# A change to a kernel

A Trainium2 kernel in raw Bass. Each change is traced through the code before it is run; then its result is given, and at the end why.

## The inputs

From the reference program:

~~~python
D_MODEL = 2048
BATCH = 1
SEQ = 256
DEPTH = 1
CHUNK = 64
N_META = 16
LEAD_PAD = CHUNK - N_META
Q_BLOCK = 128
MIX_WIDTH = D_MODEL
RET_WIDTH = MIX_WIDTH // 2
MLA_WIDTH = MIX_WIDTH - RET_WIDTH
RET_HEADS = 8
RET_HEAD_DIM = RET_WIDTH // RET_HEADS
MLA_HEADS = 8
MLA_V_DIM = MLA_WIDTH // MLA_HEADS
MLA_NOPE_DIM = 128
MLA_ROPE_DIM = 64
Q_LORA = 512
KV_LORA = 256
MLA_QK_DIM = MLA_NOPE_DIM + MLA_ROPE_DIM
D_FF = 4 * D_MODEL
ROPE_BASE = 10000.0
EPS = 1e-6
IN_SIZES = [RET_WIDTH, RET_WIDTH, RET_WIDTH, RET_WIDTH, Q_LORA, KV_LORA, MLA_ROPE_DIM]
IN_WIDTH = int(sum(IN_SIZES))
IN_SPLITS = [int(v) for v in np.cumsum(IN_SIZES)[:-1]]
kernel_name = "hymba_retention_mla_streaming_block"
_drawn_inputs = setup_inputs
def setup_inputs(seed: int = 0) -> dict:
    key = jax.random.key(seed)
    ks = jax.random.split(key, 16)
    f32 = jnp.float32
    def w(k, shape, fan_in):
        return jax.random.normal(k, shape, f32) * (fan_in ** -0.5)
    def gain(k, shape):
        return 1.0 + 0.02 * jax.random.normal(k, shape, f32)
    return {
        "x": jax.random.normal(ks[0], (BATCH, SEQ, D_MODEL), f32),
        "meta_tokens": jax.random.normal(ks[1], (N_META, D_MODEL), f32),
        "norm_mix_g": gain(ks[2], (DEPTH, D_MODEL)),
        "w_in": w(ks[3], (DEPTH, D_MODEL, IN_WIDTH), D_MODEL),
        "ret_out_g": gain(ks[4], (DEPTH, RET_WIDTH)),
        "q_norm_g": gain(ks[5], (DEPTH, Q_LORA)),
        "w_uq": w(ks[6], (DEPTH, Q_LORA, MLA_HEADS * MLA_QK_DIM), Q_LORA),
        "kv_norm_g": gain(ks[7], (DEPTH, KV_LORA)),
        "w_uk": w(ks[8], (DEPTH, KV_LORA, MLA_HEADS * MLA_NOPE_DIM), KV_LORA),
        "w_uv": w(ks[9], (DEPTH, KV_LORA, MLA_HEADS * MLA_V_DIM), KV_LORA),
        "mla_out_g": gain(ks[10], (DEPTH, MLA_WIDTH)),
        "w_o": w(ks[11], (DEPTH, MIX_WIDTH, D_MODEL), MIX_WIDTH),
        "norm_mlp_g": gain(ks[12], (DEPTH, D_MODEL)),
        "w_up": w(ks[13], (DEPTH, D_MODEL, D_FF), D_MODEL),
        "w_down": w(ks[14], (DEPTH, D_FF, D_MODEL), D_FF),
        "final_norm_g": gain(ks[15], (D_MODEL,)),
    }
def setup_inputs(seed=0):
    import zlib
    import numpy as np
    out = dict(_drawn_inputs(seed))
    spreads = {}
    factors = {'ret_out_g': 8.0,
     'q_norm_g': 4.841,
     'kv_norm_g': 3.386,
     'mla_out_g': 4.997,
     'norm_mlp_g': 3.66,
     'final_norm_g': 2.751}
    for name, (base, spread) in spreads.items():
        noise = np.random.default_rng([zlib.crc32(name.encode()), seed]).standard_normal(out[name].shape)
        drawn = base * np.exp(spread * noise) if base else spread * noise
        out[name] = __import__('jax').numpy.asarray(drawn.astype(out[name].dtype))
    for name, factor in factors.items():
        out[name] = (out[name] * factor).astype(out[name].dtype)
    return out
~~~

## The kernel

This version passes the check below. Parts that the changes do not touch are left out, as marked.

~~~python
from contextlib import ExitStack
import numpy as np
import concourse.bass as bass
from concourse import mybir
F32 = mybir.dt.float32
F32R = mybir.dt.float32r
ALU = mybir.AluOpType
ACT = mybir.ActivationFunctionType
AX = mybir.AxisListType
P = 128
D = 2048
FRAMES = 256
META = 16
TOK = META + FRAMES
CHUNK = 64
HEADS = 8
HD = 128
NOPE, ROPE = 128, 64
QL, KVL = 512, 256
DFF = 8192
EPS = 1e-6
KT = D // P
W = KT * P
RAWS = 4
C_KV, C_CQ, C_KR, C_HEAD0 = 0, 2, 6, 7
C_HEAD = C_HEAD0 + 3
C_GATE7 = C_HEAD + 4 * (HEADS - 1)
C_WO = C_GATE7 + 1
C_MLP = C_WO + KT
HALF_F = DFF // P // 2
# ... lines 31 to 41 stand in the diff
STORES = (0, 5, 10, 14, KT)
POOL_SCALED = (4, 9, 12, 13)
SIDE_Q, SIDE_R, SIDE_K, SIDE_V, SIDE_END = 0, 512, 1024, 1280, 1536
# ... lines 45 to 48 left out
G_END = 70
# ... lines 50 to 66 stand in the diff
    with ctx:
        sem = {n: ctx.enter_context(nc.semaphore(n)) for n in EVENTS}
# ... lines 69 to 73 left out
        def place(name, shape, dt=F32):
            t = nc.alloc_sbuf_tensor_at(name, [P] + shape, dt, offset=here[0])
            size = 4
            for n in shape:
                size *= n
            here[0] += (size + 31) // 32 * 32
            return t
# ... lines 81 to 83 left out
        xs = place("xs", [KT, 2 * TOK], F32R)
        hid_at = here[0]
# ... lines 86 to 92 stand in the diff
        sum_sq = place("sum_sq", [FRAMES])
        rstd = place("rstd", [FRAMES])
# ... lines 95 to 97 left out
        t2 = place("t2", [FRAMES])
# ... lines 99 to 101 left out
        cq = place("cq", [QL // P, FRAMES])
        cqs = place("cqs", [QL // P, 2 * FRAMES], F32R)
# ... lines 104 to 115 left out
        side_hi = place("side_hi", [SIDE_V], F32R)
        zk = place("zk", [TOK])
        swk = place("swk", [TOK])
        zq = place("zq", [FRAMES])
        swq = place("swq", [FRAMES])
        rq = place("rq", [FRAMES])
# ... lines 122 to 129 stand in the diff
        kn = place("kn", [TOK])
        pt_f = place("pt_f", [3, P])
        probs = place("probs", [SCORES])
        gate_z = place("gate_z", [FRAMES])
# ... lines 134 to 152 left out
        side_lo = place("side_lo", [SIDE_V], F32R)
        ret_s = place("ret_s", [640])
        q_rstd = place("q_rstd", [FRAMES])
        cen = place("cen", [FRAMES])
        gate = place("gate", [FRAMES])
# ... lines 158 to 161 left out
        acc = [bank(f"acc{i}") for i in range(2)]
        ps_qn, ps_qr, ps_kn, ps_v, ps_x, ps_y = (bank(n) for n in ("ps_qn", "ps_qr", "ps_kn", "ps_v", "ps_x", "ps_y"))
# ... lines 164 to 181 left out
        def _(sp):
            def load(src, c, more=0):
                if c >= RAWS:
                    sp.wait_ge(sem["lo_ready"], 2 * (c - RAWS) + 2 + 2 * more)
# ... lines 186 to 205 left out
            sp.wait_ge(sem["gate"], HEADS)
            sp.wait_ge(sem["gate_exp"], HEADS)
            sp.wait_ge(sem["ret_v"], 2 * HEADS)
            sp.dma_start(res[:], x_frames).then_inc(sem["x_back"], 16)
# ... lines 210 to 219 left out
            for a, b in zip(STORES, STORES[1:]):
                on_pool = sum(k < b for k in POOL_SCALED)
                sp.wait_ge(sem["fin_out"], b - on_pool)
                sp.wait_ge(sem["fin_pool"], on_pool)
                sp.dma_start(out[:, a:b, :], res[:, a:b, :]).then_inc(sem["stored"], 16)
            sp.wait_ge(sem["stored"], 16 * (len(STORES) - 1))
        @block.tensor
# ... lines 227 to 234 stand in the diff
                        pe.wait_ge(sem["lo_ready"], 2 * c + n // 8 + 1 + 2 * more)
                    if n == 0 and first and b >= 2:
                        pe.wait_ge(sem["acc_read"], b - 1 + bmore)
                    if ready is not None:
# ... lines 239 to 254 stand in the diff
                return lambda k: steps[k]() if k in steps else None
            def narrow(c, more=0, ready=None):
                a = acc[c % 2][:, 0:TOK]
                for k in range(KT):
                    if k % 8 == 0:
                        pe.wait_ge(sem["lo_ready"], 2 * c + k // 8 + 1 + 2 * more)
                    if k == 0 and c >= 2:
                        pe.wait_ge(sem["acc_read"], c - 1 + more)
                    if ready is not None:
                        ready(k)
                    wh = hi[c % 2][:, k * P:k * P + P]
                    wl = lo[c % 2][:, k * P:k * P + P]
# ... lines 267 to 270 left out
                        m.then_inc(sem["chunk_used"], 1)
            def mla_project(h, first=False):
# ... lines 273 to 277 left out
                pe.wait_ge(sem["side_lo"], h + 1)
                for (o, col, done) in ((ps_qn, SIDE_Q, sem["qn_ps"]), (ps_qr, SIDE_R, sem["qr_ps"])):
# ... lines 280 to 291 stand in the diff
                    wl = side_lo[:, SIDE_K + k * P:SIDE_K + (k + 1) * P]
                    mm(ps_kn[:, 0:TOK], wl, ckvs[:, k, 0:TOK], k == 0, False)
                    mm(ps_kn[:, 0:TOK], wh, ckvs[:, k, TOK:], False, False)
                    m = mm(ps_kn[:, 0:TOK], wh, ckvs[:, k, 0:TOK], False, k == KVL // P - 1)
                m.then_inc(sem["kn_ps"], 1)
# ... lines 297 to 300 left out
                m.then_inc(sem["v_ps"], 1)
            def mla_scores(h):
                pe.wait_ge(sem["qn_ready"], h + 1)
                pe.wait_ge(sem["kn_ready"], h + 1)
                pe.wait_ge(sem["qr_ready"], h + 1)
# ... lines 306 to 311 left out
                pe.wait_ge(sem["v_ready"], 2 * h + 2)
# ... lines 313 to 316 left out
            def mla_values(h):
                pe.wait_ge(sem["pt_f"], h + 1)
                pe.wait_ge(sem["pt_m"], h + 1)
                mm(ps_qn[:, 0:FRAMES], v_sb[:, 1, :], pt_f[:, 0:2, :].rearrange("p a t -> p (a t)"), True, False)
                mm(ps_qn[:, P:FRAMES], v_sb[:, 2, :], pt_f[:, 2, :], False, False)
                mm(ps_qn[:, 0:FRAMES], v_sb[:, 0, :], pt_m[:], False, True).then_inc(sem["mla_o_ps"], 1)
# ... lines 323 to 325 left out
                pe.wait_ge(sem["acc_read"], C_HEAD + 4 * g)
# ... lines 327 to 340 left out
            def ret_var(g):
                pe.wait_ge(sem["ret_sq"], g + 1)
                mm(ps_y[:, 0:FRAMES], ones, sq[:]).then_inc(sem["var_ps"], 1)
            def x_parts(k):
# ... lines 345 to 373 stand in the diff
                mla_turn(h)
# ... lines 375 to 379 left out
                head(i + 1, i)
# ... lines 381 to 394 stand in the diff
                    ret_var(HEADS - 1)
                if tile < HEADS:
# ... lines 397 to 403 stand in the diff
                for j in range(4):
                    wo_block(C_WO + j, 4 * i)
            for half in range(2):
                c0, b0 = C_MLP + half * C_HALF, C_MLP + half * B_HALF
# ... lines 408 to 417 stand in the diff
                with pe.Fori(1, HALF_F // 4) as i:
                    for j in range(4):
                        up(j, 4 * i)
                cd, bd = c0 + HALF_F, b0 + HALF_F
                def down(n, more=0, bmore=0, guard=False):
# ... lines 423 to 429 stand in the diff
                down(1)
# ... lines 431 to 437 stand in the diff
        @block.scalar
        def _(act):
            def copy(o, i):
                return act.activation(o, i, ACT.Copy)
            def split_hi(c, part, more=0):
                if c < 0 or c >= C_END:
                    return
                if c == 0 and part == 0:
                    act.wait_ge(sem["first_half"], 16)
                elif part == 0 or c == 0:
                    act.wait_ge(raw_landed[c % RAWS], 16 * (c // RAWS + 1) + 4 * more)
# ... lines 449 to 465 stand in the diff
                act.wait_ge(sem["side_landed"], 16 * h + 16)
                copy(side_hi[:], side[:, 0:SIDE_V]).then_inc(sem["side_hi"], 1)
            act.wait_ge(sem["meta_pad"], 2)
# ... lines 469 to 473 left out
                act.activation(xs[:, k, 0:TOK], x_in[:, k, :], ACT.Identity, scale=gain(G_MIX + k)).then_inc(sem["x_hi"], 1)
# ... lines 475 to 481 left out
            for c in range(2):
                split_hi(c + 2, 0)
                split_hi(c + 2, 1)
# ... lines 485 to 491 stand in the diff
                               scale=gain(G_Q + k)).then_inc(sem["cq_hi"], 1)
# ... lines 493 to 505 left out
            act.wait_ge(sem["chunk_used"], 2 * C_KR + 2)
            copy(zk[:], acc[C_KR % 2][:, 0:TOK]).then_inc(sem["acc_read"], 1)
            split_hi(8, 1)
# ... lines 509 to 516 stand in the diff
            def k_block(h, c, more):
                split_hi(c + 2, 0, more)
                act.wait_ge(sem["chunk_used"], 2 * c + 2 + 2 * more)
# ... lines 520 to 522 left out
                copy(swk[64:128, :], a[0:64, 0:TOK]).then_inc(sem["acc_read"], 1)
                split_hi(c + 2, 1, more)
            def v_block(h, c, more):
# ... lines 526 to 535 stand in the diff
            def mla_exp(h):
                for n, (c0, keys) in enumerate(((0, Q0K), (Q0K, Q1K))):
# ... lines 538 to 556 left out
                act.activation(z[:], ps_y[:, 0:FRAMES], ACT.Sqrt, bias=eps, scale=1.0 / HD).then_inc(sem["ret_sd"], 1)
# ... lines 558 to 567 stand in the diff
            act.wait_ge(sem["v_ps"], 1)
            side_load(1)
            v_block(0, C_HEAD0 + 2, 0)
            mla_turned(0)
            mla_square(0)
# ... lines 573 to 583 stand in the diff
                    ret_decay(h)
                if not last:
                    act.wait_ge(sem["v_ps"], h + 1)
# ... lines 587 to 596 left out
            with act.Fori(1, HEADS - 2) as i:
# ... lines 598 to 604 stand in the diff
# ... lines 605 to 608 left out
                act.activation(hid[:, HEADS + k, 0:FRAMES], mla_o[:, k, :], ACT.Identity,
                               scale=gain(G_MLA + k)).then_inc(sem["mla_hi"], 1)
            split_hi(C_GATE7 + 2, 0)
# ... lines 612 to 629 stand in the diff
            with act.Fori(0, KT // 4) as i:
# ... lines 631 to 662 stand in the diff
                                       scale=gain(G_FIN + n)).then_inc(sem["fin_g"], 1)
# ... lines 664 to 668 left out
            act.wait_ge(sem["fin_ps"], 1)
            act.activation(z[:], ps_x[:, 0:FRAMES], ACT.Sqrt, bias=eps, scale=1.0 / D).then_inc(sem["fin_sd"], 1)
        @block.vector
        def _(dve):
            def tt(o, a, b, op):
                return dve.tensor_tensor(o, a, b, op)
            def split_lo(c, part, more=0):
                if c >= C_END:
                    return
# ... lines 678 to 686 stand in the diff
                                         in1=xs[:, k, 0:TOK].bitcast(F32), op0=ALU.mult,
                                         op1=ALU.subtract).then_inc(sem["x_lo"], 1)
# ... lines 689 to 702 left out
                dve.wait_ge(sem["chunk_used"], 2 * c + 2)
                dve.tensor_copy(ckv[:, c, :], acc[c % 2][:, 0:TOK]).then_inc(sem["acc_read"], 1)
            dve.wait_ge(sem["kv_sq"], 1)
            tt(kv_sq[:, 0, :], kv_sq[:, 0, :], kv_sq[:, 1, :], ALU.add).then_inc(sem["kv_sum"], 1)
            def side_rest(h):
                dve.wait_ge(sem["side_hi"], h + 1)
# ... lines 709 to 715 stand in the diff
# ... lines 716 to 726 left out
            dve.reciprocal(rstdx[:], rx_sd[:]).then_inc(sem["rstdx"], 1)
            dve.wait_ge(sem["rstdx"], 1)
# ... lines 729 to 748 left out
            dve.wait_ge(sem["acc_read"], C_KR + 1)
# ... lines 750 to 762 left out
            tt(q_rstd[:], cq_var[:], rstdx[:, META:], ALU.mult).then_inc(sem["stat"], 1)
# ... lines 764 to 772 stand in the diff
                tt(swq[:], swq[:], sin_r[:, META:], ALU.mult).then_inc(sem["rq_sin"], 1)
# ... lines 774 to 778 left out
                dve.wait_ge(sem["acc_read"], c + 1 + m)
# ... lines 780 to 784 left out
            def v_norm(h, c, m):
                split_lo(c + 2, 0, m)
                dve.wait_ge(sem["chunk_used"], 2 * c + 2 + 2 * m)
# ... lines 788 to 801 stand in the diff
                tt(qr[0:ROPE, :], qr[0:ROPE, :], qr_v[0:ROPE, :], ALU.add).then_inc(sem["qr_ready"], 1)
# ... lines 803 to 836 left out
            def ret_norm(g):
# ... lines 838 to 842 left out
                dve.wait_ge(sem["gate"], g + 1)
                dve.scalar_tensor_tensor(out=cen[:], in0=r[:], scalar=gain(G_RET + g), in1=gate[:], op0=ALU.mult,
                                         op1=ALU.mult).then_inc(sem["ret_a"], 1)
# ... lines 846 to 861 stand in the diff
# ... lines 862 to 866 left out
# ... lines 867 to 877 stand in the diff
# ... lines 878 to 900 left out
            for k in range(POOL_TILE):
# ... lines 902 to 908 stand in the diff
            dve.wait_ge(sem["gate_exp"], HEADS)
            dve.wait_ge(sem["ret_sd"], HEADS)
            dve.scalar_tensor_tensor(out=gate[:], in0=gate[:], scalar=1.0, in1=z[:], op0=ALU.add,
                                     op1=ALU.mult).then_inc(sem["gate_den"], 1)
            dve.wait_ge(sem["gate_den"], HEADS)
# ... lines 914 to 916 left out
            dve.wait_ge(sem["gate"], HEADS)
# ... lines 918 to 921 left out
# ... lines 922 to 953 stand in the diff
                for j in range(4):
                    up(j, j, root=half == 0 and j == 0)
# ... lines 956 to 958 left out
                cd, bd = c0 + HALF_F, b0 + HALF_F
                def down(n, j0, m=0, ahead=True):
                    c = cd + 2 * j0
                    if ahead:
# ... lines 963 to 974 stand in the diff
                    for j in range(2):
                        down(2 * i + j, j, 4 * i)
                down(KT - 2, 0, 4 * (KT // 2 - 1), True)
                down(KT - 1, 1, 4 * (KT // 2 - 1), half == 0)
            dve.wait_ge(sem["fin_sd"], 1)
            dve.reciprocal(rstd[:], z[:]).then_inc(sem["fin_rstd"], 1)
            dve.wait_ge(sem["fin_rstd"], 1)
            dve.wait_ge(sem["fin_g"], KT)
            for k in range(KT):
                if k not in POOL_SCALED:
                    tt(res[:, k, :], res[:, k, :], rstd[:], ALU.mult).then_inc(sem["fin_out"], 1)
        @block.gpsimd
        def _(pool):
            def tt(o, a, b, op):
                return pool.tensor_tensor(o, a, b, op)
            pool.memset(v_sb[:, 0, :], 0.0).then_inc(sem["meta_pad"], 1)
            pool.memset(pt_m[:], 0.0).then_inc(sem["meta_pad"], 1)
            pool.memset(ret_s[:, FRAMES + P:], 0.0).then_inc(sem["meta_pad"], 1)
            pool.memset(sum_sq[:], 0.0).then_inc(sem["meta_pad"], 1)
# ... lines 994 to 1004 left out
                pool.wait_ge(sem["acc_read"], c + 1 + m)
                tt(rq[:], zq[:], cos_r[:, META:], ALU.mult).then_inc(sem["rq_cos"], 1)
            def k_cos(h, c, m):
                pool.wait_ge(sem["acc_read"], c + 1 + m)
                tt(rk[:], zk[:], cos_r, ALU.mult).then_inc(sem["rk_cos"], 1)
            def qr_cos(h):
                pool.wait_ge(sem["qr_raw"], h + 1)
                tt(qr[0:ROPE, :], qr_z[0:ROPE, :], cos_q, ALU.mult).then_inc(sem["qr_u"], 1)
# ... lines 1013 to 1021 stand in the diff
            pool.wait_ge(sem["cq_lo"], QL // P)
            pool.memset(ret_v[:, 0, :], 0.0).then_inc(sem["meta_pad"], 1)
# ... lines 1024 to 1027 left out
            k_cos(0, C_HEAD0 + 1, 0)
            pool.wait_ge(sem["meta_pad"], 5)
# ... lines 1030 to 1036 stand in the diff
                k_cos(h, c + 2, m)
                mla_sum(h)
            g = HEADS - 1
# ... lines 1040 to 1076 stand in the diff
                tt(res[:, k, :], res[:, k, :], rstd[:], ALU.mult).then_inc(sem["fin_pool"], 1)
# ... lines 1078 to 1117 left out
def kernel(x, meta_tokens, norm_mix_g, w_in, ret_out_g, q_norm_g, w_uq, kv_norm_g, w_uk, w_uv, mla_out_g, w_o,
# ... lines 1119 to 1126 left out
    order = [blocks(wckv), blocks(wcq), blocks(np.concatenate([wkr, swapped(wkr)], 1)), bq[0:1], bk[0:1], bv[0:1]]
# ... lines 1128 to 1139 left out
    half = DFF // 2
    down = a(w_down)[0].reshape(2, DOWN_PER_BLOCK, D, D)
    down = np.stack([np.stack([blocks(down[i, j]) for j in range(DOWN_PER_BLOCK)], 1) for i in range(2)])
    down = down.reshape(-1, P, W)
    frames = rows(a(x)[0].T)
# ... lines 1145 to 1158 left out
~~~

## The check

Each version is built for the chip and then run in the instruction-level simulator with its race detector on. The run must end, and the outputs must be finite and agree with the reference within bounds. A version can fail by a data race, a semaphore race, a deadlock, NaN or inf, wrong values, a read of memory that it has not written, or a refusal by the build. The simulator fills memory that was never written with NaN and refuses most reads of bytes that still belong to an earlier tile. The race detector takes semaphore waits and drains, with what follows from them, as order. Queue order serves between TensorE's matmuls and transposes, except in the row-tile case below; on another engine it does not order a compute instruction's write after an earlier compute instruction's read, whatever the distance. It also counts as data races, when nothing orders them, two engines on one PSUM bank and 32-partition quadrant, reads included; two matmuls from different row tiles of one tiling mode into one bank and quadrant; and two Pool instructions in which different Q7 cores both read or both write the same 16 partitions, the cores being counted from each operand's start partition. A wait on an engine's compute instruction covers its earlier compute instructions. Most reads of SBUF or PSUM bytes last written under another tensor's name are refused, padding included.

## Change 1, to the kernel above

~~~diff
--- before.py
+++ after.py
@@ -31,11 +31,6 @@
 DOWN_PER_BLOCK = HALF_F // KT
 C_HALF = HALF_F + DOWN_PER_BLOCK * KT
 B_HALF = HALF_F + KT
-W_HEAD0 = 4
-W_HEAD = 5
-W_GATE7 = W_HEAD + 2 * (HEADS - 1)
-W_WO = W_GATE7 + 1
-W_MLP = W_WO + KT
 C_END = C_MLP + 2 * C_HALF
 WO_ORDER = [*range(HEADS - 1), *range(HEADS, 2 * HEADS), HEADS - 1]
 POOL_TILE = 4
@@ -50,17 +45,17 @@
 F0, F1 = META, META + P
 Q0K, Q1K = META + P, TOK
 SCORES = Q0K + Q1K
-EVENTS = """hi_ready lo_ready chunk_used acc_read half_b
+EVENTS = """hi_ready lo_ready chunk_used acc_read
 x_hi x_lo meta_pad ssx ss_x_ps ss_q_ps ss_k_ps rx_sd rstdx cq_raw cq_sq cq_sum cq_sd cq_scaled cq_hi cq_lo cq_var kv_var
 kv_raw kv_sq kv_sum kv_sd kv_scaled kv_hi kv_lo kr_raw kr_ready tables stat
-side_hi side_lo qn_ps qr_ps kn_ps v_ps qn_b qr_b qn_raw qn_ready qr_raw qr_ready qr_u kn_ready v_ready
+side_hi side_lo qn_ps qr_ps kn_ps v_ps qn_ready qr_raw qr_ready qr_u kn_ready v_ready
 mla_s_ps mla_s mla_max mla_exp mla_inv mla_p pt_ps pt_m pt_f mla_o_ps mla_o mla_sq mla_ss mla_ss_ps mla_sd
 mla_rstd mla_a mla_a_pool mla_hi mla_lo
 rq_raw rq_sw rq_cos rq_sin rq_ready rk_raw rk_cos rk_sin rk_ready decay ret_s_ps ret_y_ps ret_s ret_v
 ret_o_ps ret_o cen_ps cen ret_sq var_ps ret_sd ret_inv ret_y ret_a ret_hi ret_lo
-gate_raw gate_z gate_exp gate_den gate_inv gate
-x_back wo_res h_ready m_hi m_lo h_sq h_ss h_ss_ps h_sd h_rstd
-up_z up_r up_sq up_hi up_lo dn_res dn_h dn_sq dn_ss fin_ps fin_sd fin_rstd fin_out fin_g fin_pool last_a stored
+gate_raw gate_exp gate_den gate_inv gate
+x_back h_ready m_hi m_lo h_sq h_ss h_ss_ps h_sd h_rstd
+ up_sq up_hi up_lo dn_h dn_sq dn_ss fin_ps fin_sd fin_rstd fin_out fin_g fin_pool stored
 side_landed first_half gains_landed consts_landed table_in""".split()
 def hymba_block(nc, w_in, w_side, w_o, w_up, w_down, x_all, x_frames, gains_in, consts_in, out):
     ctx = ExitStack()
@@ -86,7 +81,6 @@
         hid = place("hid", [HALF_F, 2 * FRAMES], F32R)
         res_at = here[0]
         res = place("res", [KT, FRAMES])
-        half_b = [place(f"half_b{i}", [FRAMES]) for i in range(2)]
         gains = place("gains", [G_END])
         consts = place("consts", [K_END])
         rstdx = place("rstdx", [TOK])
@@ -122,8 +116,6 @@
         assert here[0] <= hid_at + 2 * KT * TOK * 4
         here[0] = res_at
         qn = place("qn", [FRAMES])
-        qn_b = place("qn_b", [FRAMES])
-        qr_b = place("qr_b", [FRAMES])
         qr_z = place("qr_z", [FRAMES])
         qr_v = place("qr_v", [FRAMES])
         qr = place("qr", [FRAMES])
@@ -227,8 +219,8 @@
         def _(pe):
             def mm(o, l, m, start=True, stop=True):
                 return pe.matmul(o, l, m, start=start, stop=stop)
-            def wide(c, b, wide_of, hi_of, more=0, bmore=0, first=True, last=True, order=None, ready=None):
-                a = acc[b % 2]
+            def frames(c, b, lo_of, hi_of, more=0, bmore=0, first=True, last=True, order=None, ready=None):
+                a = acc[b % 2][:, 0:FRAMES]
                 order = order or list(range(KT))
                 for n, k in enumerate(order):
                     if n % 8 == 0:
@@ -239,16 +231,13 @@
                         ready(k)
                     wh = hi[c % 2][:, k * P:k * P + P]
                     wl = lo[c % 2][:, k * P:k * P + P]
-                    end = last and n == KT - 1
-                    if end:
-                        mm(a[:, FRAMES:], wl, hi_of(k), False, False)
-                    m = mm(a[:].rearrange("p (a t) -> p a t", a=2), wh, wide_of(k), first and n == 0, end)
-                    if not end:
-                        m = mm(a[:, FRAMES:], wl, hi_of(k), False, False)
+                    mm(a, wl, hi_of(k), first and n == 0, False)
+                    mm(a, wh, lo_of(k), False, False)
+                    m = mm(a, wh, hi_of(k), False, last and n == KT - 1)
                     if n % 8 == 7:
                         m.then_inc(sem["chunk_used"], 1)
-            def x_wide(k):
-                return xs[:, k, :].rearrange("p (a t) -> p a t", a=2)[:, :, META:]
+            def x_rest(k):
+                return xs[:, k, TOK + META:]
             def x_hi(k):
                 return xs[:, k, META:TOK]
             def inside(steps):
@@ -280,12 +269,9 @@
                     for k in range(QL // P):
                         wh = side_hi[:, col + k * P:col + (k + 1) * P]
                         wl = side_lo[:, col + k * P:col + (k + 1) * P]
-                        end = k == QL // P - 1
-                        if end:
-                            mm(o[:, FRAMES:], wl, cqs[:, k, 0:FRAMES], False, False)
-                        m = mm(o[:], wh, cqs[:, k, :], k == 0, end)
-                        if not end:
-                            mm(o[:, FRAMES:], wl, cqs[:, k, 0:FRAMES], False, False)
+                        mm(o[:, 0:FRAMES], wl, cqs[:, k, 0:FRAMES], k == 0, False)
+                        mm(o[:, 0:FRAMES], wh, cqs[:, k, FRAMES:], False, False)
+                        m = mm(o[:, 0:FRAMES], wh, cqs[:, k, 0:FRAMES], False, k == QL // P - 1)
                     m.then_inc(done, 1)
                 for k in range(KVL // P):
                     wh = side_hi[:, SIDE_K + k * P:SIDE_K + (k + 1) * P]
@@ -345,29 +331,29 @@
                 pe.wait_ge(sem["x_lo"], k + 1)
             narrow(0, ready=x_parts)
             narrow(1)
-            wide(2, 2, x_wide, x_hi)
-            wide(3, 3, x_wide, x_hi)
+            frames(2, 2, x_rest, x_hi)
+            frames(3, 3, x_rest, x_hi)
             pe.wait_ge(sem["consts_landed"], 16)
             pe.wait_ge(sem["ssx"], 5)
             mm(ps_x[:, 0:TOK], ones, x_sq[:, 0, :]).then_inc(sem["ss_x_ps"], 1)
             pe.wait_ge(sem["kv_sum"], 1)
             mm(ps_v[:, 0:TOK], ones, kv_sq[:, 0, :]).then_inc(sem["ss_k_ps"], 1)
-            wide(4, 4, x_wide, x_hi)
-            wide(5, 5, x_wide, x_hi)
+            frames(4, 4, x_rest, x_hi)
+            frames(5, 5, x_rest, x_hi)
             narrow(6)
             pe.wait_ge(sem["cq_sum"], QL // P)
             mm(ps_y[:, 0:FRAMES], ones, cq_ss[:]).then_inc(sem["ss_q_ps"], 1)
-            wide(C_HEAD0, C_HEAD0, x_wide, x_hi)
+            frames(C_HEAD0, C_HEAD0, x_rest, x_hi)
             narrow(C_HEAD0 + 1, ready=inside({5: lambda: mla_project(0, True)}))
             narrow(C_HEAD0 + 2, ready=inside({4: lambda: mla_scores(0)}))
             mla_turn(0)
             def head(h, i, first=False):
                 c = C_HEAD
                 m = 4 * i
-                wide(c, c, x_wide, x_hi, m, m, ready=inside({6: lambda: mla_values(0)}) if first else None)
+                frames(c, c, x_rest, x_hi, m, m, ready=inside({6: lambda: mla_values(0)}) if first else None)
                 mla_project(h)
                 ret_scores(h - 1, first)
-                wide(c + 1, c + 1, x_wide, x_hi, m, m)
+                frames(c + 1, c + 1, x_rest, x_hi, m, m)
                 mla_scores(h)
                 ret_values(h - 1)
                 narrow(c + 2, m)
@@ -381,14 +367,14 @@
             def mla_total():
                 pe.wait_ge(sem["mla_ss"], HEADS)
                 mm(ps_kn[:, 0:FRAMES], ones, sum_sq[:]).then_inc(sem["mla_ss_ps"], 1)
-            wide(C_GATE7, C_GATE7, x_wide, x_hi, ready=inside({
+            frames(C_GATE7, C_GATE7, x_rest, x_hi, ready=inside({
                 3: lambda: ret_scores(HEADS - 1), 7: mla_total, 13: lambda: ret_values(HEADS - 1)}))
-            def hid_wide(k):
-                return hid[:, k, :].rearrange("p (a t) -> p a t", a=2)
+            def hid_rest(k):
+                return hid[:, k, FRAMES:]
             def hid_hi(k):
                 return hid[:, k, 0:FRAMES]
             def wo_block(c, more=0):
-                wide(c, c, lambda k: hid_wide(WO_ORDER[k]), lambda k: hid_hi(WO_ORDER[k]), more, more)
+                frames(c, c, lambda k: hid_rest(WO_ORDER[k]), lambda k: hid_hi(WO_ORDER[k]), more, more)
             def mixed(k):
                 tile = WO_ORDER[k]
                 if tile == 2:
@@ -397,7 +383,7 @@
                     pe.wait_ge(sem["ret_lo"], tile + 1)
                 else:
                     pe.wait_ge(sem["mla_lo"], tile - HEADS + 1)
-            wide(C_WO, C_WO, lambda k: hid_wide(WO_ORDER[k]), lambda k: hid_hi(WO_ORDER[k]), ready=mixed)
+            frames(C_WO, C_WO, lambda k: hid_rest(WO_ORDER[k]), lambda k: hid_hi(WO_ORDER[k]), ready=mixed)
             for j in range(1, 4):
                 wo_block(C_WO + j)
             with pe.Fori(1, KT // 4) as i:
@@ -408,10 +394,10 @@
                 def m_parts(k):
                     pe.wait_ge(sem["m_lo"], k + 1)
                 def up(j, more=0, ready=None):
-                    wide(c0 + j, b0 + j, x_wide, x_hi, more, more, ready=ready)
+                    frames(c0 + j, b0 + j, x_rest, x_hi, more, more, ready=ready)
                 up(0, ready=m_parts if half == 0 else None)
                 if half == 0:
-                    pe.wait_ge(sem["h_ss"], KT)
+                    pe.wait_ge(sem["h_ss"], KT + 1)
                     mm(ps_x[:, 0:FRAMES], ones, sum_sq[:]).then_inc(sem["h_ss_ps"], 1)
                 for j in range(1, 4):
                     up(j)
@@ -423,7 +409,7 @@
                     for part in range(DOWN_PER_BLOCK):
                         def up_parts(k, part=part):
                             pe.wait_ge(sem["up_lo"], half * HALF_F + part * KT + k + 1)
-                        wide(cd + DOWN_PER_BLOCK * n + part, bd + n, lambda k: hid_wide(part * KT + k),
+                        frames(cd + DOWN_PER_BLOCK * n + part, bd + n, lambda k: hid_rest(part * KT + k),
                              lambda k: hid_hi(part * KT + k), more, bmore, first=part == 0,
                              last=part == DOWN_PER_BLOCK - 1, ready=up_parts if guard else None)
                 down(0, guard=True)
@@ -431,7 +417,7 @@
                 with pe.Fori(1, KT // 2) as i:
                     down(0, 4 * i, 2 * i)
                     down(1, 4 * i, 2 * i)
-            pe.wait_ge(sem["dn_ss"], 2 * KT - 1)
+            pe.wait_ge(sem["dn_ss"], 2 * KT + 1)
             mm(ps_x[:, 0:FRAMES], ones, sum_sq[:], True, False)
             pe.wait_ge(sem["dn_sq"], 2 * KT)
             mm(ps_x[:, 0:FRAMES], ones, sq[:], False, True).then_inc(sem["fin_ps"], 1)
@@ -449,17 +435,9 @@
                 if c >= 2:
                     act.wait_ge(sem["chunk_used"], 2 * (c - 2) + part + 1 + 2 * more)
                 copy(halves(hi, c, part), raw_half(c, part)).then_inc(sem["hi_ready"], 1)
-            def b_copy(c, w, more=0):
-                act.wait_ge(sem["chunk_used"], 2 * c + 2 + 2 * more)
-                return copy(half_b[w % 2][:], acc_of[0][:, FRAMES:]).then_inc(sem["half_b"], 1)
-            acc_of = [None]
-            def wide_block(c, b, w, more=0, ahead=True):
-                acc_of[0] = acc[b % 2]
-                if ahead:
-                    split_hi(c + 2, 0, more)
-                b_copy(c, w, more)
-                if ahead:
-                    split_hi(c + 2, 1, more)
+            def split_both(c, more=0):
+                split_hi(c, 0, more)
+                split_hi(c, 1, more)
             def side_load(h):
                 act.dma_start(side[:], w_side[h]).then_inc(sem["side_landed"], 16)
             def side_split(h):
@@ -485,7 +463,7 @@
             act.wait_ge(sem["acc_read"], C_CQ)
             act.activation(kv_sq[:], ckv[:], ACT.Square).then_inc(sem["kv_sq"], 1)
             def cq_block(k):
-                wide_block(C_CQ + k, C_CQ + k, k)
+                split_both(C_CQ + k + 2)
                 act.wait_ge(sem["acc_read"], C_CQ + k + 1)
                 act.activation(cq_sq[:, k, :], cq[:, k, :], ACT.Square).then_inc(sem["cq_sq"], 1)
                 act.activation(cqs[:, k, 0:FRAMES], cq[:, k, :], ACT.Identity,
@@ -509,8 +487,8 @@
             act.wait_ge(sem["cq_var"], 1)
             act.activation(cq_sd[:], cq_var[:], ACT.Sqrt, bias=eps, scale=1.0 / QL).then_inc(sem["cq_sd"], 1)
             side_split(0)
-            def q_block(h, c, w, more):
-                wide_block(c, c, w, more)
+            def q_block(h, c, more):
+                split_both(c + 2, more)
                 act.wait_ge(sem["acc_read"], c + 1 + more)
                 copy(swq[0:64, :], zq[64:128, :]).then_inc(sem["rq_sw"], 1)
                 copy(swq[64:128, :], zq[0:64, :]).then_inc(sem["rq_sw"], 1)
@@ -526,10 +504,6 @@
                 split_hi(c + 2, 0, more)
                 split_hi(c + 2, 1, more)
             def mla_in(h):
-                act.wait_ge(sem["qn_ps"], h + 1)
-                copy(qn_b[:], ps_qn[:, FRAMES:]).then_inc(sem["qn_b"], 1)
-                act.wait_ge(sem["qr_ps"], h + 1)
-                copy(qr_b[:], ps_qr[:, FRAMES:]).then_inc(sem["qr_b"], 1)
                 act.wait_ge(sem["v_ps"], h + 1)
                 copy(v_sb[0:META, 0, :], ps_v[0:META, 0:P]).then_inc(sem["v_ready"], 1)
                 copy(v_sb[:, 1:3, :].rearrange("p a t -> p (a t)"), ps_v[:, P:3 * P]).then_inc(sem["v_ready"], 1)
@@ -558,10 +532,10 @@
             def ret_round(g):
                 act.wait_ge(sem["ret_a"], g + 1)
                 copy(hid[:, g, 0:FRAMES], cen[:]).then_inc(sem["ret_hi"], 1)
-            def gate_exp(g):
-                act.wait_ge(sem["gate_z"], g + 1)
+            def gate_exp(g, c, more):
+                act.wait_ge(sem["acc_read"], c + 1 + more)
                 act.activation(gate[:], gate_z[:], ACT.Exp, scale=-1.0).then_inc(sem["gate_exp"], 1)
-            q_block(0, C_HEAD0, W_HEAD0, 0)
+            q_block(0, C_HEAD0, 0)
             mla_in(0)
             k_block(0, C_HEAD0 + 1, 0)
             mla_exp(0)
@@ -573,11 +547,11 @@
             side_split(1)
             def head(h, i, first=False, last=False):
                 c, m = C_HEAD, 4 * i
-                wide_block(c, c, W_HEAD, m)
+                split_both(c + 2, m)
                 ret_decay(h - 1, first)
                 mla_in(h)
-                gate_exp(h - 1)
-                q_block(h, c + 1, W_HEAD + 1, m)
+                gate_exp(h - 1, c, m)
+                q_block(h, c + 1, m)
                 ret_out(h - 1)
                 mla_exp(h)
                 if last:
@@ -598,7 +572,6 @@
                 head(i + 1, i)
             head(HEADS - 1, HEADS - 2, last=True)
             g = HEADS - 1
-            acc_of[0] = acc[C_GATE7 % 2]
             act.wait_ge(sem["mla_ss_ps"], 1)
             act.activation(rstd[:], ps_kn[:, 0:FRAMES], ACT.Sqrt, bias=eps, scale=1.0 / (HEADS * HD)).then_inc(sem["mla_sd"], 1)
             def mla_round(k):
@@ -612,18 +585,18 @@
             mla_round(0)
             mla_round(1)
             ret_out(g)
-            b_copy(C_GATE7, W_GATE7)
             mla_round(2)
             mla_round(3)
             ret_root(g)
-            gate_exp(g)
+            gate_exp(g, C_GATE7, 0)
             for k in range(4, HEADS):
                 mla_round(k)
             split_hi(C_GATE7 + 2, 1)
             ret_round(g)
             def wo_block(j, j0, more=0):
-                wide_block(C_WO + j0, C_WO + j0, W_WO + j0, more)
+                split_both(C_WO + j0 + 2, more)
                 act.wait_ge(sem["acc_read"], C_WO + j0 + 1 + more)
+                act.wait_ge(sem["h_ss"], j + 1)
                 act.activation(sq[:], res[:, j, :], ACT.Square).then_inc(sem["h_sq"], 1)
                 act.activation(xs[:, j, META:TOK], res[:, j, :], ACT.Identity,
                                scale=gain(G_MLP + j)).then_inc(sem["m_hi"], 1)
@@ -631,32 +604,30 @@
                 for j in range(4):
                     wo_block(4 * i + j, j, 4 * i)
             for half in range(2):
-                c0, b0, w0 = C_MLP + half * C_HALF, C_MLP + half * B_HALF, W_MLP + half * B_HALF
+                c0, b0 = C_MLP + half * C_HALF, C_MLP + half * B_HALF
                 def up(n, j0, more=0, root=False):
-                    wide_block(c0 + j0, b0 + j0, w0 + j0, more)
+                    split_both(c0 + j0 + 2, more)
                     if root:
                         act.wait_ge(sem["h_ss_ps"], 1)
                         act.activation(rstd[:], ps_x[:, 0:FRAMES], ACT.Sqrt, bias=eps, scale=1.0 / D).then_inc(sem["h_sd"], 1)
-                    act.wait_ge(sem["up_r"], n + 1 + half * HALF_F)
+                    act.wait_ge(sem["acc_read"], b0 + j0 + 1 + more)
                     act.activation(sq[:], r[:], ACT.Square).then_inc(sem["up_sq"], 1)
                     act.activation(hid[:, n, 0:FRAMES], r[:], ACT.Square).then_inc(sem["up_hi"], 1)
                 if half == 1:
-                    act.wait_ge(sem["dn_ss"], KT)
+                    act.wait_ge(sem["dn_ss"], KT + 1)
                 for j in range(4):
                     up(j, j, root=half == 0 and j == 0)
                 with act.Fori(1, HALF_F // 4) as i:
                     for j in range(4):
                         up(4 * i + j, j, 4 * i)
-                cd, bd, wd = c0 + HALF_F, b0 + HALF_F, w0 + HALF_F
+                cd, bd = c0 + HALF_F, b0 + HALF_F
                 def down(n, j0, more=0, ahead=True):
                     c = cd + 2 * j0
                     if ahead:
-                        split_hi(c + 2, 0, more)
-                        split_hi(c + 2, 1, more)
-                    wide_block(c + 1, bd + j0, wd + j0, more, ahead)
+                        split_both(c + 2, more)
+                        split_both(c + 3, more)
                     act.wait_ge(sem["acc_read"], bd + n + 1)
-                    if half == 1 and not ahead:
-                        act.wait_ge(sem["dn_ss"], 2 * KT - 1)
+                    act.wait_ge(sem["dn_ss"], n + 1 + half * (KT + 1))
                     act.activation(sq[:], res[:, n, :], ACT.Square).then_inc(sem["dn_sq"], 1)
                     if half == 1:
                         act.activation(res[:, n, :], res[:, n, :], ACT.Identity,
@@ -678,9 +649,9 @@
                 dve.wait_ge(sem["hi_ready"], 2 * c + part + 1 + 2 * more)
                 tt(halves(lo, c, part), raw_half(c, part), halves(hi, c, part).bitcast(F32),
                    ALU.subtract).then_inc(sem["lo_ready"], 1)
-            def sum_ab(o, b, w, wmore=0):
-                dve.wait_ge(sem["half_b"], w + 1 + wmore)
-                return tt(o, acc[b % 2][:, 0:FRAMES], half_b[w % 2][:], ALU.add)
+            def block_done(c, b, more=0):
+                dve.wait_ge(sem["chunk_used"], 2 * c + 2 + 2 * more)
+                return acc[b % 2][:, 0:FRAMES]
             def x_rest(k):
                 dve.wait_ge(sem["x_hi"], k + 1)
                 dve.scalar_tensor_tensor(out=xs[:, k, TOK:], in0=x_in[:, k, :], scalar=gain(G_MIX + k),
@@ -709,7 +680,7 @@
                 tt(side_lo[:], side[:, 0:SIDE_V], side_hi[:].bitcast(F32), ALU.subtract).then_inc(sem["side_lo"], 1)
             def cq_block(k):
                 split_lo(C_CQ + k + 2, 0)
-                sum_ab(cq[:, k, :], C_CQ + k, k).then_inc(sem["acc_read"], 1)
+                dve.tensor_copy(cq[:, k, :], block_done(C_CQ + k, C_CQ + k)).then_inc(sem["acc_read"], 1)
                 split_lo(C_CQ + k + 2, 1)
                 dve.wait_ge(sem["cq_sq"], k + 1)
                 if k == 0:
@@ -764,9 +735,9 @@
             dve.wait_ge(sem["stat"], 5)
             tt(cos_q, cos_q, q_rstd[0:ROPE, :], ALU.mult).then_inc(sem["tables"], 1)
             tt(sin_q, sin_q, q_rstd[ROPE:, :], ALU.mult).then_inc(sem["tables"], 1)
-            def q_sum(h, c, w, m, wm):
+            def q_out(h, c, m):
                 split_lo(c + 2, 0, m)
-                sum_ab(zq[:], c, w, wm).then_inc(sem["acc_read"], 1)
+                dve.tensor_copy(zq[:], block_done(c, c, m)).then_inc(sem["acc_read"], 1)
                 split_lo(c + 2, 1, m)
             def q_rope(h):
                 dve.wait_ge(sem["rq_sw"], 2 * h + 2)
@@ -788,14 +759,12 @@
                 tt(rv[:], acc[c % 2][:, 0:TOK], rstdx[:], ALU.mult).then_inc(sem["acc_read"], 1)
                 split_lo(c + 2, 1, m)
             def mla_in(h):
-                dve.wait_ge(sem["qn_b"], h + 1)
-                tt(qn[:], ps_qn[:, 0:FRAMES], qn_b[:], ALU.add).then_inc(sem["qn_raw"], 1)
-                dve.wait_ge(sem["qr_b"], h + 1)
-                tt(qr_z[:], ps_qr[:, 0:FRAMES], qr_b[:], ALU.add).then_inc(sem["qr_raw"], 1)
+                dve.wait_ge(sem["qn_ps"], h + 1)
+                tt(qn[:], ps_qn[:, 0:FRAMES], q_rstd[:], ALU.mult).then_inc(sem["qn_ready"], 1)
+                dve.wait_ge(sem["qr_ps"], h + 1)
+                dve.tensor_copy(qr_z[:], ps_qr[:, 0:FRAMES]).then_inc(sem["qr_raw"], 1)
                 dve.wait_ge(sem["kn_ps"], h + 1)
                 dve.tensor_copy(kn[:], ps_kn[:, 0:TOK]).then_inc(sem["kn_ready"], 1)
-                dve.wait_ge(sem["qn_raw"], h + 1)
-                tt(qn[:], qn[:], q_rstd[:], ALU.mult).then_inc(sem["qn_ready"], 1)
                 dve.wait_ge(sem["qr_raw"], h + 1)
                 tt(qr_v[0:ROPE, :], qr_z[ROPE:, :], sin_q, ALU.mult).then_inc(sem["qr_u"], 1)
                 dve.wait_ge(sem["qr_u"], 2 * h + 2)
@@ -846,16 +815,16 @@
             def ret_rest(g):
                 dve.wait_ge(sem["ret_hi"], g + 1)
                 tt(hid[:, g, FRAMES:], cen[:], hid[:, g, 0:FRAMES].bitcast(F32), ALU.subtract).then_inc(sem["ret_lo"], 1)
-            def gate_sum(g, c, w, m, wm):
+            def gate_norm(g, c, m):
                 split_lo(c + 2, 0, m)
-                sum_ab(gate_z[:], c, w, wm).then_inc(sem["acc_read"], 1)
+                tt(gate_z[:], block_done(c, c, m), rstdx[:, META:], ALU.mult).then_inc(sem["acc_read"], 1)
                 split_lo(c + 2, 1, m)
             def gate_inv(g):
                 dve.wait_ge(sem["gate_exp"], g + 1)
                 dve.tensor_scalar(gate[:], gate[:], 1.0, None, ALU.add).then_inc(sem["gate_den"], 1)
                 dve.wait_ge(sem["gate_den"], g + 1)
                 dve.reciprocal(gate[:], gate[:]).then_inc(sem["gate_inv"], 1)
-            q_sum(0, C_HEAD0, W_HEAD0, 0, 0)
+            q_out(0, C_HEAD0, 0)
             mla_in(0)
             q_rope(0)
             k_rope(0, C_HEAD0 + 1, 0)
@@ -867,11 +836,11 @@
             side_rest(1)
             def head(h, i, last=False):
                 c, m = C_HEAD, 4 * i
-                gate_sum(h - 1, c, W_HEAD, m, 2 * i)
+                gate_norm(h - 1, c, m)
                 mla_in(h)
                 ret_in(h - 1)
                 gate_inv(h - 1)
-                q_sum(h, c + 1, W_HEAD + 1, m, 2 * i)
+                q_out(h, c + 1, m)
                 mla_softmax(h)
                 q_rope(h)
                 mla_norm(h)
@@ -902,7 +871,7 @@
                 mla_scale(k)
             mla_rest(0)
             mla_rest(1)
-            sum_ab(gate_z[:], C_GATE7, W_GATE7).then_inc(sem["acc_read"], 1)
+            tt(gate_z[:], block_done(C_GATE7, C_GATE7), rstdx[:, META:], ALU.mult).then_inc(sem["acc_read"], 1)
             split_lo(C_GATE7 + 2, 0)
             mla_rest(2)
             mla_rest(3)
@@ -922,32 +891,30 @@
             mla_rest(7)
             ret_rest(g)
             split_lo(C_GATE7 + 2, 1)
-            def residual(n, b, res_ready):
-                dve.wait_ge(res_ready[0], res_ready[1])
-                tt(res[:, n, :], acc[b % 2][:, 0:FRAMES], t2[:], ALU.add).then_inc(sem["acc_read"], 1)
+            def residual(n, c, b, more):
+                tt(res[:, n, :], block_done(c, b, more), res[:, n, :], ALU.add).then_inc(sem["acc_read"], 1)
             def wo_block(j, j0, m=0):
                 split_lo(C_WO + j0 + 2, 0, m)
-                residual(j, C_WO + j0, (sem["wo_res"], j + 1))
+                residual(j, C_WO + j0, C_WO + j0, m)
                 split_lo(C_WO + j0 + 2, 1, m)
                 dve.wait_ge(sem["m_hi"], j + 1)
                 dve.scalar_tensor_tensor(out=xs[:, j, TOK + META:], in0=res[:, j, :], scalar=gain(G_MLP + j),
                                          in1=xs[:, j, META:TOK].bitcast(F32), op0=ALU.mult,
                                          op1=ALU.subtract).then_inc(sem["m_lo"], 1)
+            dve.wait_ge(sem["x_back"], 16)
             with dve.Fori(0, KT // 4) as i:
                 for j in range(4):
                     wo_block(4 * i + j, j, 4 * i)
             for half in range(2):
-                c0, b0, w0 = C_MLP + half * C_HALF, C_MLP + half * B_HALF, W_MLP + half * B_HALF
+                c0, b0 = C_MLP + half * C_HALF, C_MLP + half * B_HALF
                 def up(n, j0, m=0, root=False):
                     split_lo(c0 + j0 + 2, 0, m)
-                    sum_ab(z[:], b0 + j0, w0 + j0, m).then_inc(sem["acc_read"], 1)
                     if root:
                         dve.wait_ge(sem["h_sd"], 1)
                         dve.reciprocal(rstd[:], rstd[:]).then_inc(sem["h_rstd"], 1)
                         dve.wait_ge(sem["h_rstd"], 1)
-                    dve.wait_ge(sem["acc_read"], b0 + j0 + 1 + m)
-                    dve.scalar_tensor_tensor(out=r[:], in0=z[:], scalar=0.0, in1=rstd[:], op0=ALU.max,
-                                             op1=ALU.mult).then_inc(sem["up_r"], 1)
+                    dve.scalar_tensor_tensor(out=r[:], in0=block_done(c0 + j0, b0 + j0, m), scalar=0.0, in1=rstd[:],
+                                             op0=ALU.max, op1=ALU.mult).then_inc(sem["acc_read"], 1)
                     split_lo(c0 + j0 + 2, 1, m)
                     dve.wait_ge(sem["up_hi"], n + 1 + half * HALF_F)
                     tt(hid[:, n, FRAMES:], sq[:], hid[:, n, 0:FRAMES].bitcast(F32), ALU.subtract).then_inc(sem["up_lo"], 1)
@@ -963,12 +930,7 @@
                         split_lo(c + 2, 0, m)
                         split_lo(c + 2, 1, m)
                         split_lo(c + 3, 0, m)
-                    if half == 1 and not ahead:
-                        sum_ab(t2[:], bd + j0, W_MLP + 2 * B_HALF - 1).then_inc(sem["last_a"], 1)
-                        dve.wait_ge(sem["last_a"], 1)
-                        tt(res[:, n, :], t2[:], res[:, n, :], ALU.add).then_inc(sem["acc_read"], 1)
-                    else:
-                        residual(n, bd + j0, (sem["dn_res"], n + 1 + half * KT))
+                    residual(n, c + 1, bd + j0, m)
                     if ahead:
                         split_lo(c + 3, 1, m)
                 with dve.Fori(0, KT // 2 - 1) as i:
@@ -1013,9 +975,6 @@
             def mla_sum(h):
                 pool.wait_ge(sem["mla_sq"], h + 1)
                 tt(sum_sq[:], sum_sq[:], t2[:], ALU.add).then_inc(sem["mla_ss"], 1)
-            def gate_norm(g, c, m):
-                pool.wait_ge(sem["acc_read"], c + 1 + m)
-                tt(gate_z[:], gate_z[:], rstdx[:, META:], ALU.mult).then_inc(sem["gate_z"], 1)
             def gate_mul(g):
                 pool.wait_ge(sem["gate_inv"], g + 1)
                 tt(gate[:], gate_z[:], gate[:], ALU.mult).then_inc(sem["gate"], 1)
@@ -1030,7 +989,6 @@
             mla_sum(0)
             with pool.Fori(0, HEADS - 1) as i:
                 c, m, h = C_HEAD, 4 * i, i + 1
-                gate_norm(h - 1, c, m)
                 qr_cos(h)
                 gate_mul(h - 1)
                 q_cos(h, c + 1, m)
@@ -1040,37 +998,29 @@
             pool.wait_ge(sem["mla_rstd"], 1)
             for k in range(POOL_TILE, HEADS):
                 tt(mla_o[:, k, :], mla_o[:, k, :], rstd[:], ALU.mult).then_inc(sem["mla_a_pool"], 1)
-            gate_norm(g, C_GATE7, 0)
-            pool.wait_ge(sem["gate_z"], HEADS)
+            pool.wait_ge(sem["acc_read"], C_GATE7 + 1)
             pool.wait_ge(sem["cen"], HEADS)
             tt(cen[:], cen[:], gate_z[:], ALU.mult).then_inc(sem["gate"], 1)
-            def res_sum(n, w, wm, done):
-                pool.wait_ge(sem["half_b"], w + 1 + wm)
-                tt(t2[:], half_b[w % 2][:], res[:, n, :], ALU.add).then_inc(done, 1)
             pool.wait_ge(sem["mla_ss_ps"], 1)
-            pool.memset(sum_sq[:], 0.0).then_inc(sem["meta_pad"], 1)
-            pool.wait_ge(sem["meta_pad"], 6)
-            pool.wait_ge(sem["x_back"], 16)
+            pool.memset(sum_sq[:], 0.0).then_inc(sem["h_ss"], 1)
+            pool.wait_ge(sem["h_ss"], 1)
             with pool.Fori(0, KT // 4) as i:
                 for j in range(4):
-                    res_sum(4 * i + j, W_WO + j, 4 * i, sem["wo_res"])
                     pool.wait_ge(sem["h_sq"], 4 * i + j + 1)
                     tt(sum_sq[:], sum_sq[:], sq[:], ALU.add).then_inc(sem["h_ss"], 1)
             for half in range(2):
-                w0 = W_MLP + half * B_HALF + HALF_F
-                pool.wait_ge(sem["h_ss_ps"] if half == 0 else sem["dn_ss"], 1 if half == 0 else KT)
-                pool.memset(sum_sq[:], 0.0).then_inc(sem["meta_pad"], 1)
-                pool.wait_ge(sem["meta_pad"], 7 + half)
-                def down(n, w, wm, last=False):
+                pool.wait_ge(sem["h_ss_ps"] if half == 0 else sem["dn_ss"], 1 if half == 0 else KT + 1)
+                pool.memset(sum_sq[:], 0.0).then_inc(sem["dn_ss"], 1)
+                pool.wait_ge(sem["dn_ss"], half * (KT + 1) + 1)
+                def down(n, last=False):
                     if not last:
-                        res_sum(n, w, wm, sem["dn_res"])
                         pool.wait_ge(sem["dn_sq"], n + 1 + half * KT)
                         tt(sum_sq[:], sum_sq[:], sq[:], ALU.add).then_inc(sem["dn_ss"], 1)
                 with pool.Fori(0, KT // 2 - 1) as i:
                     for j in range(2):
-                        down(2 * i + j, w0 + j, 2 * i)
-                down(KT - 2, w0 + KT - 2, 0)
-                down(KT - 1, w0 + KT - 1, 0, half == 1)
+                        down(2 * i + j)
+                down(KT - 2)
+                down(KT - 1, half == 1)
             pool.wait_ge(sem["fin_rstd"], 1)
             pool.wait_ge(sem["fin_g"], KT)
             for k in POOL_SCALED:
~~~

### Trace

1. The hunks in order:
 - The W_* constants go. EVENTS drops half_b, qn_b, qr_b, qn_raw, gate_z, wo_res, up_z, up_r, dn_res and last_a.
 - The half_b, qn_b and qr_b buffers go.
 - On PE, `wide` becomes `frames`: three matmuls into `acc[b % 2][:, 0:FRAMES]`. The ps_qn and ps_qr chains change likewise, and the h_ss and dn_ss waits become KT+1 and 2*KT+1.
 - On ACT, b_copy goes, split_both arrives, and gate_exp waits on acc_read. The wo, up and down blocks wait on h_ss, acc_read and dn_ss.
 - On DVE, block_done reads acc after chunk_used. qn, qr_z, gate_z, r and res are written straight from PSUM, and x_back is waited on.
 - On Pool, gate_norm and res_sum go, and the sum_sq memsets increment h_ss and dn_ss.

2. PE arithmetic. The old form put wh*hi in the low half and wh*lo + wl*hi in the high half, and their sum was used. The new form adds wl*hi, wh*lo and wh*hi in columns 0 to 255. Only the first carries start (`first and n == 0`), and stop is on the last. `xs[:, k, TOK + META:]` is 544-288 = 256 columns, and `hid[:, k, FRAMES:]` is 256. The Trainium skill's PSUM page says a group needs the clearing flag on its first matmul only, which holds here. For ps_qn and ps_qr the first is `k == 0` on wl, also right. No reader of a high half remains in the printed code.

3. Does DVE read acc before PE finishes, or on a wrong count? `chunk_used` rises twice a chunk, so chunk c ends at 2c+2.
 - wo, i=3, j=3: the wait is 2(C_WO+3)+2+24, which is chunk C_WO+15.
 - down n=0 waits on chunk cd+1. n=5 (i=2, j=1) has c=cd+2, m=8 and waits on chunk cd+11 = cd+2*5+1. n=15 has m=28 and waits on chunk cd+31.
 - The banks follow b's parity: m is a multiple of 4 and n's parity equals j0.
 - PE reuse waits `acc_read >= b-1+bmore`, and in the `frames` blocks acc_read is now incremented by the one instruction that reads the bank. Closed.

4. Can acc_read be met by different increments? ACT makes the k-block one after its own q_block wait on acc_read c+1. DVE's v one follows DVE's `wait_ge(sem["acc_read"], c + 1 + m)` for k. The gate, q, wo, up and down increments are all DVE's. The order is a single chain.

5. Lost order from half_b. Did DVE lean on ACT's progress at b_copy? In heads, cq, wo and up, DVE's preceding `split_lo(c+2, 0)` waits hi_ready for the split_hi that stood directly before b_copy, so the ACT coverage is the same. Two places lack it. The GATE7 block writes only gate_z: gate_exp(6) was waited on in gate_inv(6), and Pool's gate_mul(6) in ret_norm(6) by `gate >= 7`. The very last down writes res[15], whose half-0 ACT read precedes ACT's up_hi, which DVE waited on in half 1.

6. The gate path. gate_exp(g) waits acc_read c+1+m, incremented by the gate_z write. It overwrites `gate`, last read by DVE in ret_norm(g-1), earlier on DVE than that write and so covered. Pool's gate_mul reads gate_z after gate_inv, which follows DVE's write. The tail waits `acc_read >= C_GATE7+1` and cen 8. SP's x_back still waits gate 8 and gate_exp 8, so gate_z is dead before res is loaded.

7. MLA inputs.
 - qn is written after qn_ps h+1, which PE reaches after mla_scores(h-1), the reader of the old qn.
 - qr_z(h) follows DVE's and Pool's reads of head h-1, through `qr_u >= 2(h-1)+2`.
 - Pool's qr_cos writes qr after qr_raw h+1, behind qr_ps, so behind the old scores.
 - PE rewrites the ps_qn and ps_qr projections only after mla_scores waited on qn_ready and qr_ready. The waits at the head of mla_project are left out and unchanged.
 - q_rstd was finished before, under `stat >= 5`.
 - Each new tensor_tensor has one PSUM operand and an fp32 SBUF output, which is legal.

8. sum_sq and sq in wo. The memset brings h_ss to 1. ACT j=0 waits 1; then Pool waits h_sq 1 and its add makes 2. ACT j=1 waits 2, which covers Pool's read of sq. At j=15 ACT waits 16, and the final add makes 17, PE's KT+1. Pool's in-place chain is ordered as well: its wait on h_sq j+1 comes from an ACT instruction that waited on the previous add.

9. dn_ss. In half 0 the memset makes 1. ACT n waits n+1 and Pool's add makes n+2, so the end is 17. ACT's half 1 and Pool's memset both wait 17. The memset makes 18, and ACT n=0 waits 0+1+17 = 18. Fifteen adds make 33. ACT n=15 waits 33 and PE waits 2*16+1 = 33, then dn_sq 32. No increment is missing, and only Pool increments dn_ss. The half-0 memset waits h_ss_ps, so PE has read the old sum.

10. Up blocks. DVE writes r from acc and rstd; ACT reads r twice after acc_read. DVE's next r write follows `up_hi >= n+1`. ACT's next sq write waits the next acc_read, whose instruction follows DVE's read of sq. At the root, DVE holds acc b0 until h_sd. PE issues the h_ss matmul straight after up(0), needing only Pool's h_ss 17 from the wo stage, and up(1) needs acc_read b0 and the lo_ready of its own chunk, which DVE makes in the last wo block. There is no cycle. ACT's rows of hid are free, since PE's readers precede the block whose acc_read is awaited.

11. res. DVE now waits x_back before the wo loop, with splits done through chunk C_WO+1. Could SP's earlier loads need more lo_ready? A load waits for both halves of its chunk, and chunk C_WO+2's second half formerly also came after the x_back dependency. A load placed ahead of x_back therefore cannot need more than before. In-place `res` is read by ACT only after acc_read, and m_lo's read follows m_hi.

12. Space only shrinks: 2048 bytes leave after res and 2048 leave the overlay on res. The other overlay lines are left out. The printed members end their use before x_back by step 6.

13. No fault was found. The riskiest access is ACT's rewrite of sq while Pool may still add it, since res_sum's old ordering is gone. It is closed by `act.wait_ge(sem["h_ss"], j + 1)` and the dn_ss wait with its KT+1 base. The forecast is that the check is passed.

Verdict before the run: it passes the check (chance of passing: 88 in 100).

### Result

The version passed the check. It also gave the right result on a Trainium2 chip.

## Why change 1 passed

A near version failed with a data race:

~~~text
RaceCondition: Single-core race (core 0)
WRITE(sq_65) without proper synchronization with prior op READ(sq_65) which is Pool instruction #61, but this WRITE is only synchronized with Pool instructions through #59.
Prior Instruction I-6285 :  PL TensorTensor wait:S[h_sq]>=R[Pool_tmp_6282] out=[dt.float32@sum_sq_63_set:[[256, 128], [1, 256]]] in=[dt.float32@sum_sq_63_set:[[256, 128], [1, 256]], dt.float32@sq_65_set:[[256, 128], [1, 256]]] op=AluOpType.add  update:S[h_ss]++1
[cut]
~~~

From that version to this one (the hunks that bear on the fault; 4 others are left out):

~~~diff
--- before.py
+++ after.py
@@ -398,5 +398,5 @@
                 up(0, ready=m_parts if half == 0 else None)
                 if half == 0:
-                    pe.wait_ge(sem["h_ss"], KT)
+                    pe.wait_ge(sem["h_ss"], KT + 1)
                     mm(ps_x[:, 0:FRAMES], ones, sum_sq[:]).then_inc(sem["h_ss_ps"], 1)
                 for j in range(1, 4):
@@ -597,4 +597,5 @@
                 split_both(C_WO + j0 + 2, more)
                 act.wait_ge(sem["acc_read"], C_WO + j0 + 1 + more)
+                act.wait_ge(sem["h_ss"], j + 1)
                 act.activation(sq[:], res[:, j, :], ACT.Square).then_inc(sem["h_sq"], 1)
                 act.activation(xs[:, j, META:TOK], res[:, j, :], ACT.Identity,
@@ -1003,6 +1003,6 @@
             tt(cen[:], cen[:], gate_z[:], ALU.mult).then_inc(sem["gate"], 1)
             pool.wait_ge(sem["mla_ss_ps"], 1)
-            pool.memset(sum_sq[:], 0.0).then_inc(sem["meta_pad"], 1)
-            pool.wait_ge(sem["meta_pad"], 6)
+            pool.memset(sum_sq[:], 0.0).then_inc(sem["h_ss"], 1)
+            pool.wait_ge(sem["h_ss"], 1)
             with pool.Fori(0, KT // 4) as i:
                 for j in range(4):
~~~

The change most easily breaks where ACT overwrites `sq` while Pool may still be adding it. In the old kernel Pool issued `res_sum` for tile j+1 after its add of tile j. DVE's `residual` waited on `wo_res`, and ACT waited on the resulting `acc_read`. That chain told ACT that the add was over.

Removing `res_sum` cuts the chain, because in the wo blocks nothing that `acc_read` waits for comes after Pool's add. `act.wait_ge(sem["h_ss"], j + 1)` replaces it. Pool's memset makes `h_ss` 1 and the add of tile j makes it j+2, so ACT's write for tile j waits for the add of tile j-1. At j=15 it waits for 16; the last add makes 17, PE's `KT + 1`.

The near version lacked that wait, and its memset incremented `meta_pad`. Its message names a `WRITE(sq_65)` and, as the prior op, Pool's TensorTensor reading `sq_65`, waiting on `h_sq` and incrementing `h_ss`. The write was ordered only through Pool #59, not #61. The printed part of the message does not show the writer. In the code the write that follows such an add is ACT's `Square` into `sq[:]` in `wo_block`, which is where the repair puts its wait.

The deciding rule, from the message and the stated detector, is that a write needs a semaphore path from the other engine's earlier read.

The trace in hindsight. The forecast was right. Step 8 decided it: it ran `h_ss` from 1 to 17 and showed that ACT's wait for j+1 covers Pool's previous read of `sq`. Step 13 named this as the riskiest access. Step 6 rests partly on left-out lines, since the place of `ret_norm(g-1)` in DVE's head is not printed; step 7 says that the waits at the head of `mla_project` are left out, and step 12 the other overlay lines. The passing run settles these for the simulator, and the reported correct chip result agrees with it.

To carry over. When a producer's instruction and its semaphore are removed, list the buffer reuses on other engines that were ordered through that semaphore. For each, find the wait that now covers the last reader, and recount it if a memset joins the same count.
